# A change to a kernel

A Trainium2 kernel in raw Bass. Each change is traced through the code before it is run; then its result is given, and at the end why.

## The inputs

From the reference program:

~~~python
D_MODEL = 1024
BATCH = 1
SEQ = 256
DEPTH = 2
N_EVEN = (DEPTH + 1) // 2
N_ODD = DEPTH // 2
DN_ALPHA = (2.0 * DEPTH) ** 0.25
DN_BETA = (8.0 * DEPTH) ** -0.25
LN_EPS = 1e-5
NEG = -1e30
Q_BLOCK = 128
GM_WIDTH = D_MODEL // 2
GM_GROUPS = 4
GM_GROUP_DIM = GM_WIDTH // GM_GROUPS
GM_CHUNK = 128
MLA_HEADS = 8
MLA_NOPE = 64
MLA_ROPE = 32
MLA_V = 64
MLA_Q_RANK = D_MODEL // 4
MLA_KV_RANK = D_MODEL // 8
ROPE_BASE = 10000.0
AB_IN = 2 * GM_WIDTH + MLA_Q_RANK + MLA_KV_RANK + MLA_ROPE
AB_MIX = GM_WIDTH + MLA_HEADS * MLA_V
AB_SPLITS = (GM_WIDTH, 2 * GM_WIDTH, 2 * GM_WIDTH + MLA_Q_RANK,
             2 * GM_WIDTH + MLA_Q_RANK + MLA_KV_RANK)
NSA_HEADS = 16
NSA_GROUPS = 2
NSA_HPG = NSA_HEADS // NSA_GROUPS
NSA_DH = 64
NSA_CMP_LEN = 32
NSA_CMP_STRIDE = 16
NSA_CMP_HIDDEN = 256
NSA_SEL_LEN = 64
NSA_TOPK = 8
NSA_SEL_QBLOCK = 64
NSA_WINDOW = 512
NSA_BRANCHES = 3
NSA_KV = NSA_GROUPS * NSA_DH
C_MIX = NSA_HEADS * NSA_DH
NSA_FORCE = 1e4
MOE_GROUPS = 4
def setup_inputs(seed=0):
    out = dict(first_inputs(seed))
    for name, value in second_inputs(seed + 1).items():
        if name != "x":
            out[name + "_2"] = value
    return out
def setup_inputs(seed=0):
    import zlib
    import numpy as np
    out = dict(_drawn_inputs(seed))
    spreads = {}
    factors = {'ab_gm_ln_b': 7.038,
     'ab_mla_q_norm': 5.566,
     'ab_mla_kv_norm': 3.625,
     'c_cmp_pos': 3.972,
     'c_gate_b': 5.108,
     'moe_b_rg': 5.027,
     'moe_b_re': 5.488,
     'norm_mix_2': 7.652,
     'norm_ffn_2': 3.483,
     'attn_q_norm_2': 8.0,
     'attn_k_norm_2': 8.0,
     'moe_b_rg_2': 7.678,
     'moe_b_re_2': 6.547,
     'final_norm_2': 2.834}
    for name, (base, spread) in spreads.items():
        noise = np.random.default_rng([zlib.crc32(name.encode()), seed]).standard_normal(out[name].shape)
        drawn = base * np.exp(spread * noise) if base else spread * noise
        out[name] = __import__('jax').numpy.asarray(drawn.astype(out[name].dtype))
    for name, factor in factors.items():
        out[name] = (out[name] * factor).astype(out[name].dtype)
    return out
~~~

## The kernel

This version passes the check below. Parts that the changes do not touch are left out, as marked.

~~~python
from contextlib import ExitStack
import numpy as np
import concourse.bass as bass
from concourse import mybir
F32 = mybir.dt.float32
I32 = mybir.dt.int32
ALU = mybir.AluOpType
ACT = mybir.ActivationFunctionType
AX = mybir.AxisListType
P = 128
D = 1024
TOK = 256
TT = TOK // P
# ... lines 14 to 19 stand in the diff
NE = NG * EPG
CAP = 32
SIDE = P // CAP
ROUNDS = NE // SIDE
MAXPASS = TOK // CAP
START = 1
UNITS = 12
CREDIT = 4
XSLOTS = 2
RUN = 2048
FN1, FN2 = D // 4, D // 2
# ... lines 31 to 33 left out
class Phase:
    def __init__(self, kind, layer, fn=0):
        self.kind, self.layer, self.fn = kind, layer, fn
        self.slot0 = 0
        self.moe = 0
        self.xt = 0
        self.h = 0
        self.ln = 0
        self.rms = 0
    def slots(self):
        if self.kind == "moe":
            return ROUNDS * moe_slots(self.fn)
# ... lines 46 to 57 stand in the diff
        def sem(name):
            return ctx.enter_context(nc.semaphore(name))
        ring = sb("ring", [P, RING, SLOT])
        X = sb("X", [P, TT, D])
        XT = sb("XT", [P, KC, TOK])
# ... lines 63 to 65 left out
        mod = sb("mod", [P, 6 * D])
# ... lines 67 to 72 left out
        work = sb("work", [P, 11248])
# ... lines 74 to 78 left out
        before = sb("before", [P, P])
# ... lines 80 to 84 left out
        half = sb("half", [P, 64])
        extra_f = sb("extra_f", [P, 4])
        extra_i = sb("extra_i", [1, 4, 2], I32)
        acc = ctx.enter_context(nc.psum_tensor("acc", [P, TT, D], F32))
        pa = ctx.enter_context(nc.psum_tensor("pa", [P, 2, 512], F32))
        pb = ctx.enter_context(nc.psum_tensor("pb", [P, 2, 512], F32))
# ... lines 91 to 97 stand in the diff
        xt_ready = sem("xt_ready")
        vec = sem("vec_step")
# ... lines 100 to 112 left out
        S = {}
# ... lines 114 to 117 left out
        class Link:
            def __init__(self, eng, s):
                self.eng, self.s, self.n = eng, s, 0
            def __call__(self, ins):
# ... lines 122 to 134 stand in the diff
            def __init__(self, t):
                self.t, self.at = t, 0
            def take(self, *shape, rows=P):
                n = 1
                for s in shape:
                    n *= s
                v = self.t[0:rows, self.at:self.at + n]
                self.at += n
                assert self.at <= self.t.shape[1], (self.at, self.t.shape)
                if len(shape) == 1:
                    return v
                names = " ".join(f"d{i}" for i in range(len(shape)))
                return v.rearrange(f"p ({names}) -> p {names}", **{f"d{i}": s for i, s in enumerate(shape) if i})
# ... lines 148 to 153 left out
        def input_wait(eng, ph, t=TT - 1):
            if ph.h == 0:
                eng.wait_ge(x_loaded, 16)
                eng.wait_ge(consts, CONSTS)
            else:
                eng.wait_ge(h_ready, TT * (ph.h - 1) + t + 1)
        def transpose_tensor(pe, src, ph=None):
            for t in range(TT):
                if ph:
                    input_wait(pe, ph, t)
                dst = by_chunk((pa, pb)[t])
# ... lines 165 to 181 left out
        class Tally:
            def __init__(self):
                self.n = 0
# ... lines 185 to 188 left out
        def pow_pool(pool, cols, eps=None):
# ... lines 190 to 195 left out
            else:
                pool.sem_inc(eps_added, 1)
            nc.gpsimd.tensor_tensor(x, x, half[:, 0:cols.stop - cols.start], ALU.pow).then_inc(rstd_ready, 1)
# ... lines 199 to 205 left out
        def ln_vector(dve, ph, link, mixed=False):
            dve.wait_ge(ln_loaded, 32 * (ph.ln + 1))
            v = nc.vector
            for t in range(TT):
# ... lines 210 to 219 left out
                link(v.scalar_tensor_tensor(x, x, mv[:, 0:1], gain[:, :], ALU.subtract, ALU.mult))
                rstd_wait(dve)
# ... lines 222 to 228 stand in the diff
            nc.scalar.activation(to, x, ACT.Square, scale=float(D) ** -0.5, accum_out=stat[:, col:col + 1]).then_inc(squared, 1)
            act.wait_ge(squared, squares.next())
            act.sem_inc(ready, 1)
        def squares_scalar(act, first, to=junk):
# ... lines 233 to 235 left out
        def scale_vector(dve, ln, link, which):
            dve.wait_ge(ln_loaded, 32 * (ln + 1))
            link(nc.vector.scalar_tensor_tensor(shift[:, :], mod_of(which + 1), 1.0, gain[:, :], ALU.add, ALU.mult))
            dve.sem_inc(ln_used, 1)
        def modulate_vector(dve, link, which, t, h):
# ... lines 241 to 253 left out
            last.then_inc(h_ready, 1)
            dve.wait_ge(h_ready, h)
# ... lines 256 to 267 left out
        area = Area(work)
        m_xg = XT[:, :, 0:P]
# ... lines 270 to 272 left out
        m_silu = area.take(512)
        m_hh = area.take(512)
# ... lines 275 to 288 stand in the diff
        xfreed = sem("xslot_freed")
        by_run = sem("source_by_run")
# ... lines 291 to 295 left out
        def moe_names(ph):
            if ph.fn == FN1:
                return a["moe_w_gate"][ph.layer], a["moe_w_up"][ph.layer], a["moe_w_down"][ph.layer]
            return a["moe_w1_2"][ph.layer], a["moe_w3_2"][ph.layer], a["moe_w2_2"][ph.layer]
# ... lines 300 to 343 left out
        def router_vector(dve, ph, link):
# ... lines 345 to 358 left out
            v.tensor_tensor(m_g[1], lg, bc(gmax.unsqueeze(2), [P, TT, NG]), ALU.subtract).then_inc(rexp_in, 1)
# ... lines 360 to 383 left out
            link(v.tensor_reduce(extra_f[:, 2:3], pb[:, 1, 0:NE], AX.X, ALU.max))
            link(v.tensor_scalar(m_s[:, 8:12, :].rearrange("p a b -> p (a b)")[:, 0:MAXPASS - 1], thresh[:, :], extra_f[:, 2:3], None, ALU.is_lt))
            link(v.tensor_reduce(extra_f[:, 0:1], m_s[:, 8:12, :].rearrange("p a b -> p (a b)")[:, 0:MAXPASS - 1], AX.X, ALU.add))
# ... lines 387 to 400 stand in the diff
            n = moe_slots(ph.fn)
            n_down = ph.fn // P
            rows = SLOT // (2 * SIDE * ph.fn)
            for i in range(n):
                dst = slot_of(i)
                wait_free(i)
                if i < n - n_down:
                    for m, w in enumerate((gate, up)):
                        h = ph.fn // FN1
                        per = moe_slots(ph.fn) - n_down
                        src = w[ex].rearrange("j (h p c r) f -> h c p j (r f)", h=h, p=P, r=rows)[i * h // per, i % (per // h)]
                        sp.dma_start(dst[:, m * SLOT // 2:(m + 1) * SLOT // 2].rearrange("p (j f) -> p j f", j=SIDE), src).then_inc(fills(i), inc)
                else:
                    for m in range(2):
                        c = i - (n - n_down)
                        src = down[bass.ds(g * SIDE + m * 2, 2)].rearrange("j (h p c) f -> h c p j f", p=P, c=2)[c // 2, c % 2]
                        sp.dma_start(dst[:, m * SLOT // 2:(m + 1) * SLOT // 2].rearrange("p (j f) -> p j f", j=2), src).then_inc(fills(i), inc)
# ... lines 418 to 432 stand in the diff
                    s0 = 4 * half + 2 * m
                    for q in range(KC // 2):
                        k = half * KC // 2 + q
                        for j in range(SIDE):
                            if q == 0 and j % 2 == 0:
                                wait_full(s0 + j // 2)
                            at = j % 2 * RUN + q * fn
                            last = nc.tensor.matmul(hbank[m][j * CAP:(j + 1) * CAP, :], m_xg[:, k, j * CAP:(j + 1) * CAP],
                                                    slot_of(s0 + j // 2)[:, at:at + fn], start=(k == 0), stop=(k == KC - 1))
                    last.then_inc(free[0], 2 * free[1])
        def whole_down_tensor(pe, ph, wait_full, free, slot_of):
            n_down = ph.fn // P
            n_up = moe_slots(ph.fn) - n_down
            for c in range(n_down):
                for h in range(2):
                    for j in range(SIDE):
# ... lines 449 to 451 left out
                        at = j % 2 * RUN + c % 2 * D + h * 512
                        last = nc.tensor.matmul(pa[j * CAP:(j + 1) * CAP, h, :], m_ht[:, c, j * CAP:(j + 1) * CAP],
                                                slot_of(i)[:, at:at + 512], start=(c == 0), stop=(c == n_down - 1))
                if c % 2:
                    last.then_inc(free[0], 2 * free[1])
        def round_tensor(pe, ph, r, t, wait_full, free, slot_of, whole=False):
            fn = ph.fn
            rows = SLOT // (2 * SIDE * fn)
            n_down = fn // P
            n_up = moe_slots(fn) - n_down
            xg_ps = pa[:, :, :].rearrange("p a (k c) -> p (a k) c", c=P)
            hbank = (pb[:, 0, 0:fn], pb[:, 1, 0:fn])
# ... lines 464 to 478 left out
            pe.wait_ge(r["xg_copied"], 2 * (t + 1) + START)
            if whole:
# ... lines 481 to 493 stand in the diff
                hh = m_hh[:, c // 2 * FN1:(c // 2 + 1) * FN1].rearrange("p (f c) -> p f c", c=2)[:, :, c % 2]
                last = nc.tensor.transpose(pb[:, 0, c * P:(c + 1) * P], hh, ident[:, :])
            last.then_inc(r["ht_ps"], 1)
            pe.wait_ge(r["ht_copied"], t + 1 + START)
            if whole:
# ... lines 499 to 509 stand in the diff
                for h in range(2):
# ... lines 511 to 525 stand in the diff
            shape = [P, TT, SIDE, CAP]
            dve.wait_ge(r["rank_next"], t + START)
            dve.wait_ge(r["gathered"], t + START)
            one = m_p.rearrange("p t (j s) -> p t j s", j=SIDE)
            gated = m_pw.rearrange("p t (j s) -> p t j s", j=SIDE)
            v.tensor_tensor(one, bc(iota[:, :].unsqueeze(1).unsqueeze(1), shape),
                            bc(m_rank[:, :, ex].unsqueeze(3), shape), ALU.is_equal).then_inc(r["p_ready"], 1)
            dve.wait_ge(r["p_ready"], t + 1 + START)
            dve.wait_ge(r["pwt_ps"], t + START)
            v.tensor_tensor(gated, one, bc(m_w[:, :, ex].unsqueeze(3), shape), ALU.mult).then_inc(r["pw_ready"], 1)
            v.tensor_scalar(m_rank[:, :, ex], m_rank[:, :, ex], float(CAP), None, ALU.subtract).then_inc(r["rank_next"], 1)
            dve.wait_ge(r["gathered"], t + 1 + START)
            v.tensor_copy(m_xg[:, 4:8, :], pa[:, 1, :].rearrange("p (k c) -> p k c", c=P)).then_inc(r["xg_copied"], 1)
# ... lines 539 to 544 stand in the diff
            freed_all(dve)
# ... lines 546 to 577 stand in the diff
            unit = UNITS // n
            with pe.If(more > 0):
                pe.wait_ge(R[0]["y_copied"], 2 * ROUNDS * (ph.moe + 1) + START)
                with pe.Fori(0, more) as ps:
                    with pe.Fori(0, ROUNDS) as g:
# ... lines 583 to 594 stand in the diff
                eng.wait_ge(R[0]["added"], ROUNDS * (ph.moe + 1) + START)
            eng.wait_ge(extra_ready, ph.moe + 1)
            more = eng.value_load(extra_i[0:1, ph.moe, 0:1], min_val=0, max_val=MAXPASS - 1)
            base = eng.value_load(extra_i[0:1, ph.moe, 1:2], min_val=0, max_val=4 * (MAXPASS - 1))
            unit = UNITS // n
            with eng.If(more > 0):
                eng.wait_ge(R[0]["added"], ROUNDS * (ph.moe + 1) + START)
                eng.wait_ge(R[0]["rank_next"], ROUNDS * (ph.moe + 1) + START)
                with eng.Fori(0, more) as ps:
# ... lines 604 to 609 stand in the diff
                eng.wait_ge(R[1]["added"], (base + more) * ROUNDS + START)
        def tables_pool(pool, link):
# ... lines 612 to 614 left out
            g.memset(half[:, :], -0.5).then_inc(consts, 1)
# ... lines 616 to 630 left out
        MODC = 6 * D // 512
        CTXC = 2 * D // 512
        area = Area(work)
        area.at = 8208
# ... lines 635 to 639 left out
        part_copied, row_ps, row_copied, sel_ready = sem("part_copied"), sem("row_ps"), sem("row_copied"), sem("selectors_ready")
        work_free = sem("work_free")
        bias_loaded = sem("bias_loaded")
        rows_moved = [sem(f"rows_moved{i}") for i in range(2)]
        def rows_count(layer, n):
            done = 0
            for l in range(layer + 1):
                for m in range(n % 2, MODC if l < layer else n + 1, 2):
                    done += 32 if l == 0 and m < CTXC else 16
            return done
        def d_part(n, early):
            return work[:, 5120 + n % 2 * 512:5632 + n % 2 * 512] if n >= early else XT[:, 2 * (n % 2):2 * (n % 2) + 2, :].rearrange("p k c -> p (k c)")
        def w_mod_sync(sp, ph, layer):
# ... lines 653 to 659 stand in the diff
            nc.vector.memset(d_cond, 0.0).then_inc(cond_ready, 1)
# ... lines 661 to 669 left out
        def block_tensor(pe, ph, layer, n, early):
            if n == 0:
                pe.wait_ge(cond_silu, layer + 1)
            else:
# ... lines 674 to 680 stand in the diff
                    last = nc.tensor.matmul(d_bank[j * CAP:(j + 1) * CAP, :], d_cond[:, k, :], w[:, k, :], start=(r == 0), stop=(r == 1))
            last.then_inc(freed, 1)
        def block_scalar(act, ph, layer, n, early):
            act.wait_ge(freed, ph.slot_mod + n + 1)
            if n >= 2:
                act.wait_ge(rows_moved[n % 2], rows_count(layer, n - 2))
            nc.scalar.copy(d_part(n, early), d_bank).then_inc(part_copied, 1)
        def rows_pool(pool, layer, early):
            if layer:
                pool.wait_ge(row_ps, MODC + CTXC)
            pool.dma_start(mod_rows[64:64 + MODC, :], a["b_mod_2"][layer].rearrange("(n c) -> n c", c=512)).then_inc(bias_loaded, 16)
            for n in range(MODC):
                pool.wait_ge(part_copied, MODC * layer + n + 1)
                part = d_part(n, early)
                pool.dma_start(mod_rows[4 * n:4 * n + 4, :], part[0:P:CAP, :]).then_inc(rows_moved[n % 2], 16)
                if layer == 0 and n < CTXC:
                    pool.dma_start(mod_rows[48 + 4 * n:52 + 4 * n, :], part[1:P:CAP, :]).then_inc(rows_moved[n % 2], 16)
# ... lines 698 to 702 left out
        def mod_tensor(pe, ph):
            pe.wait_ge(bias_loaded, 16 * (ph.layer + 1))
            for n in (MODC - 2, MODC - 1):
                pe.wait_ge(rows_moved[n % 2], rows_count(ph.layer, n))
# ... lines 707 to 716 left out
        def mod_scalar(act, ph):
# ... lines 718 to 727 left out
            for i, n in enumerate(mod_blocks(ph)):
# ... lines 729 to 731 left out
                dst = mod[:, n * 512:(n + 1) * 512] if n < MODC else c_mod[:, (n - MODC) * 512:(n - MODC + 1) * 512]
                nc.scalar.copy(dst, mod_bank(i)).then_inc(row_copied, 1)
            if ph.layer == 0:
                squares_scalar(act, ph.x0 - TT, flat_xt)
        def weights_of(w, cols, kk, i):
# ... lines 737 to 743 stand in the diff
        area = Area(work)
        area.at = 6144
# ... lines 746 to 750 left out
        s_gated, s_out = sem("gated_inverse"), sem("heads_copied")
# ... lines 752 to 812 left out
        def att_vector(dve, ph, sp):
            n0, n = ph.att0, ph.natt
            v = nc.vector
            for i in range(n + 1):
# ... lines 817 to 831 left out
                if j >= 0:
# ... lines 833 to 836 left out
                    if sp["gate"]:
                        sums = sums.rearrange("p (t u) -> p t u", u=2)
                        v.tensor_tensor(sums, sums, sp["gate"](j), ALU.mult).then_inc(s_gated, 1)
                        dve.wait_ge(s_gated, j + 1)
                    for lo, k, width in sp["rows"]:
                        x = pair_rows(sp["e"][:, j % 2, :], lo, width)
                        last = v.tensor_tensor(x, x, bc(t_s[:, j % 2, k:k + 2].unsqueeze(2), [P, 2, width]), ALU.mult)
                    last.then_inc(s_norm, 1)
        def out_tensor(pe, ph, q0):
            pe.wait_ge(s_out, ph.out0 + ph.nout)
            for t in range(TT):
# ... lines 848 to 854 stand in the diff
                    if c == 3 and t == 1:
                        last.then_inc(freed, 1)
                if t == 0:
                    last.then_inc(mix_done, 1)
            last.then_inc(freed, 1)
            pe.wait_ge(freed, q0 + 2)
            pe.sem_inc(mix_done, 1)
        NH, HD, NKV = 16, 64, 4
        NKEY = 2 * TOK
        area = Area(work)
# ... lines 865 to 870 left out
        area.at = 8480
# ... lines 872 to 905 left out
        def gqa_tensor(pe, ph):
# ... lines 907 to 911 left out
            for k in range(KC):
# ... lines 913 to 919 stand in the diff
                    for h in range(2):
# ... lines 921 to 923 left out
                if k % 2:
                    last.then_inc(freed, 1)
# ... lines 926 to 928 left out
            pe.wait_ge(part_copied, MODC + G_EARLY)
# ... lines 930 to 962 left out
        def gqa_vector(dve, ph, link):
# ... lines 964 to 1025 left out
            own = keys[:, TT * NKV:, :]
# ... lines 1027 to 1035 left out
        area = Area(work)
# ... lines 1037 to 1104 left out
        GW = D // 2
        NGM = GW // P
        QR, KVR = D // 4, D // 8
        LAT = QR + KVR + ROPE
        AB_IN = 2 * GW + LAT
# ... lines 1110 to 1115 left out
        area = Area(work)
# ... lines 1117 to 1120 left out
        area.at = 8720
# ... lines 1122 to 1137 left out
        area = Area(work)
        area.at = 6144
# ... lines 1140 to 1182 left out
        def ab_tensor(pe, ph):
            transpose_tensor(pe, X, ph)
            pe.wait_ge(xt_ready, 2 * (ph.xt + 1))
            for k in range(KC):
# ... lines 1187 to 1193 stand in the diff
                                     start=(k == 0 and m % 2 == 0), stop=(k == KC - 1), skip_group_check=True)
                for t in range(TT):
                    lat = XT[:, k, t * P:(t + 1) * P]
                    nc.tensor.matmul(acc[:, t, 0:GW], lat, w[:, GW:2 * GW], **fl)
                    last = nc.tensor.matmul(acc[:, t, 512:512 + LAT], lat, w[:, 2 * GW:AB_IN], **fl)
                if k % 2:
                    last.then_inc(freed, 1)
# ... lines 1201 to 1230 left out
            for h in range(NM):
                for t in range(TT):
                    at = (h % 4) * TOK + t * P
                    nc.tensor.transpose(acc[0:HQ, h // 4, at:at + P], b_q[:, t, h, :], ident[:, :])
                    at = (h % 2) * TOK + t * P
# ... lines 1236 to 1272 left out
        def ab_vector(dve, ph, link):
# ... lines 1274 to 1297 left out
            junk = b_rot
# ... lines 1299 to 1361 left out
        SH, SG, SD = 16, 2, 64
        CL, CS = 32, 16
        NB = TOK // CS - CL // CS + 1
        HID = 256
        SQ = SH * SD
        C_IN = SQ + 6 * SG * SD + 3 * SH
        CC = CL * SD // P
# ... lines 1369 to 1374 left out
        area = Area(work)
# ... lines 1376 to 1398 left out
        def nsa_spec(extra=None):
# ... lines 1400 to 1406 left out
            def values(i, weights):
                pair, br = i // 2, i % 2
                g = 2 * pair // (SH // SG)
                dst = [acc[u * SD:(u + 1) * SD, 0, 0:TOK] for u in range(2)]
# ... lines 1411 to 1418 left out
            return dict(CAUSAL, scores=scores, values=values, masked=True, per_pair=2, extra=extra, out=XT,
                        pt=work[:, 9200:11248].rearrange("p (a c) -> p a c", a=2),
                        gate=lambda i: n_gate[:, :, (i % 2 + 1) * SH + i // 2 * 2:(i % 2 + 1) * SH + i // 2 * 2 + 2])
# ... lines 1422 to 1427 left out
        def nsa_pool(pool, ph):
            pool.wait_ge(phase_done, ph.i)
            for dst, src in ((n_w2[:, 0, :, :], a["c_w_ck2"][0].rearrange("(c p) n -> p c n", p=P)),
                             (n_w2[:, 1, :, :], a["c_w_cv2"][0].rearrange("(c p) n -> p c n", p=P)),
                             (n_pos, a["cmp_pos_cols"]), (n_gb, a["c_gate_b"][0].partition_broadcast(P))):
                pool.dma_start(dst, src).then_inc(small, 16)
            for dst, src in ((raw[:, :], a["cond"]), (early[:, :], a["norm_mix_2"][0].partition_broadcast(P)),
# ... lines 1435 to 1437 left out
                pool.dma_start(dst, src).then_inc(small, 16)
# ... lines 1439 to 1450 left out
            tile_pows(pool, None)
        def nsa_tensor(pe, ph):
# ... lines 1453 to 1459 stand in the diff
                w = w_of(k)
                end = dict(stop=(k == KC - 1), skip_group_check=True)
# ... lines 1462 to 1478 left out
            for k in range(KC):
                w = w_of(k)
                for t in range(TT):
                    last = nc.tensor.matmul(pa[:, t, 0:VW], XT[:, k, t * P:(t + 1) * P], w[:, C_IN - VW:C_IN], start=(k == 0), stop=(k == KC - 1))
                if k % 2:
                    last.then_inc(freed, 1)
# ... lines 1485 to 1491 stand in the diff
            pe.wait_ge(n_hcp, 1)
            for i in range(2):
# ... lines 1494 to 1553 left out
        def nsa_vector(dve, ph, link):
# ... lines 1555 to 1560 left out
            for i in range(2):
                for g in range(SG):
                    seen = pb[:, i, g * TOK:(g + 1) * TOK]
                    src = bass.AP(seen.tensor, seen.offset, [list(seen.ap[0]), [2, CC], [CS, NB]])
# ... lines 1565 to 1595 left out
            dve.sem_inc(n_pr, 1)
# ... lines 1597 to 1602 left out
        last_ph = plan[-1]
# ... lines 1604 to 1612 stand in the diff
                if ph.kind != "mod":
                    dict(ab=ab_sync, nsa=nsa_sync, gqa=gqa_sync, fourier=fourier_sync, moe=moe_sync)[ph.kind](sp, ph)
            for t in range(TT):
                if final:
                    sp.wait_ge(result_ready, t + 1)
                else:
                    sp.wait_ge(phase_done, len(plan))
# ... lines 1620 to 1622 left out
        def _(pool):
            tables_pool(pool, Link(pool, poo))
            for ph in plan:
                if ph.kind == "moe":
# ... lines 1627 to 1635 left out
                    tile_pows(pool, None if ph.fn == FN1 else RMS_EPS, context_pow if before_gqa else None)
                elif ph.kind != "mod":
                    dict(ab=ab_pool, nsa=nsa_pool, gqa=gqa_pool, fourier=fourier_pool)[ph.kind](pool, ph)
            if final:
                gain_pool(pool, last_ph.ln + 1, a["final_norm_2"])
# ... lines 1641 to 1648 stand in the diff
                    pe.sem_inc(s, START)
            for ph in plan:
# ... lines 1651 to 1656 left out
        def _(act):
            for ph in plan:
                if ph.kind == "moe":
                    if ph.fn == FN2:
                        squares_scalar(act, ph.x0 - TT)
                    if ph.fn == FN1:
                        by_run_scalar(act, ph, 0)
                    transpose_scalar(act, ph.xt, XT)
# ... lines 1665 to 1671 stand in the diff
                squares_scalar(act, last_ph.x0)
        @block.vector
        def _(dve):
# ... lines 1675 to 1678 left out
            for ph in plan:
# ... lines 1680 to 1686 stand in the diff
                        ln_vector(dve, ph, link)
# ... lines 1688 to 1690 left out
                elif ph.kind != "mod":
                    dict(ab=ab_vector, nsa=nsa_vector, gqa=gqa_vector, fourier=fourier_vector)[ph.kind](dve, ph, link)
                dve.sem_inc(phase_done, 1)
                if ph.i + 1 < len(plan) and ph.fn == FN1 and plan[ph.i + 1].kind == "mod":
                    dve.sem_inc(x_ready, TT)
            if final:
                dve.wait_ge(ln_loaded, 32 * (last_ph.ln + 2))
                for t in range(TT):
                    rstd_wait(dve)
# ... lines 1700 to 1706 stand in the diff
        ph.i = i
        block1 = kind in ("ab", "nsa") or fn == FN1
        if not block1 and kind != "mod":
            h += 1
        ph.narrow = sum(q.fn == FN1 for q in plan)
        ph.slot0, ph.moe, ph.xt, ph.h, ph.ln, ph.att0, ph.out0, ph.masked0 = slot, moe, xt, h, ln, att, out_, masked
        ph.natt = {"ab": 4, "nsa": 16, "gqa": 16}.get(kind, 0)
        ph.slot_mod = slot + {"nsa": 6, "gqa": 4}.get(kind, 0)
        ph.rows0 = rows
        rows += {0: 16, 1: 12}[layer] if kind == "mod" else 0
        ph.nout = {"ab": 5, "nsa": 8, "gqa": 8, "fourier": 2}.get(kind, 0)
        small += 16 * {"ab": 0, "nsa": 9, "moe": 0, "gqa": 0, "fourier": 0, "mod": 0}[kind]
        ph.small = small
# ... lines 1720 to 1726 left out
        ph.lnh = h
        h += block1
        ph.mix = mix
# ... lines 1730 to 1732 left out
        ph.x0 = x
# ... lines 1734 to 1781 left out
~~~

## The check

Each version is built for the chip and then run in the instruction-level simulator with its race detector on. The run must end, and the outputs must be finite and agree with the reference within bounds. A version can fail by a data race, a semaphore race, a deadlock, NaN or inf, wrong values, a read of memory that it has not written, or a refusal by the build. The simulator fills memory that was never written with NaN and refuses most reads of bytes that still belong to an earlier tile. The race detector takes semaphore waits and drains, with what follows from them, as order. Queue order serves between TensorE's matmuls and transposes, except in the row-tile case below; on another engine it does not order a compute instruction's write after an earlier compute instruction's read, whatever the distance. It also counts as data races, when nothing orders them, two engines on one PSUM bank and 32-partition quadrant, reads included; two matmuls from different row tiles of one tiling mode into one bank and quadrant; and two Pool instructions in which different Q7 cores both read or both write the same 16 partitions, the cores being counted from each operand's start partition. A wait on an engine's compute instruction covers its earlier compute instructions. Most reads of SBUF or PSUM bytes last written under another tensor's name are refused, padding included.

## Change 1, to the kernel above

~~~diff
--- before.py
+++ after.py
@@ -14,6 +14,7 @@
 KC = D // P
 NEG = -1e30
 RING = 6
+DEEP = 9
 SLOT = 4096
 FILL = 32
 NG, EPG = 4, 8
@@ -46,12 +47,35 @@
         return {"ab": 6, "nsa": 20, "mod": 0, "gqa": 18, "fourier": 2}[self.kind]
 def run_parts(fn, i):
     if fn == FN1:
-        return [(0, i, 0), (1, i, 0)] if i < SIDE else [(2, 2 * (i - SIDE), 0), (2, 2 * (i - SIDE) + 1, 0)]
+        return [(i // 2, 2 * (i % 2), 0), (i // 2, 2 * (i % 2) + 1, 0)]
     half, w, pair = (i // 4, i // 2 % 2, i % 2) if i < 8 else ((i - 8) // 2, 2, i % 2)
     return [(w, 2 * pair, half), (w, 2 * pair + 1, half)]
+class Place:
+    def __init__(self, slot, use, after):
+        self.slot, self.use, self.after = slot, use, after
+def ring_places(plan):
+    places = []
+    last = {}
+    uses = [0] * DEEP
+    for ph in plan:
+        if ph.kind == "moe":
+            own = sorted(range(RING), key=lambda i: last.get(i, -1))
+            lent = list(range(RING, DEEP))
+            order = own[:4] + lent + own[4:] if ph.fn == FN1 else own[:4] + lent[:2] + own[4:] + lent[2:]
+            for i in lent:
+                last.pop(i, None)
+        else:
+            order = sorted(range(RING), key=lambda i: last.get(i, -1))
+        for n in range(ph.slots()):
+            i = order[n % len(order)]
+            uses[i] += 1
+            places.append(Place(i, uses[i], last.get(i)))
+            last[i] = len(places) - 1
+    return places
 def moe_slots(fn):
     return (2 * D * fn * SIDE + fn * D * SIDE) // (P * SLOT)
 def build_model(nc, a, out, plan):
+    at = ring_places(plan)
     with ExitStack() as ctx:
         def sb(name, shape, dt=F32):
             return ctx.enter_context(nc.sbuf_tensor(name, shape, dt))
@@ -91,7 +115,7 @@
         x_loaded = sem("x_loaded")
         select_loaded = sem("select_loaded")
         consts = sem("consts")
-        full = [sem(f"slot{i}_full") for i in range(RING)]
+        full = [sem(f"slot{i}_full") for i in range(DEEP)]
         freed = sem("slot_freed")
         h_ready = sem("h_ready")
         xt_ps = sem("xt_ps")
@@ -122,13 +146,18 @@
                 self.n += 1
                 ins.then_inc(self.s, 1)
                 self.eng.wait_ge(self.s, self.n)
+        def slot(q):
+            i = at[q].slot
+            return ring[:, i, :] if i < RING else lent[i - RING]
         def slot_wait(eng, q):
-            eng.wait_ge(full[q % RING], FILL * (q // RING + 1))
+            eng.wait_ge(full[at[q].slot], FILL * at[q].use)
+        def slot_free(sp, q):
+            if at[q].after is not None:
+                sp.wait_ge(freed, at[q].after + 1)
         def slot_fill(sp, q, parts):
-            if q >= RING:
-                sp.wait_ge(freed, q - RING + 1)
+            slot_free(sp, q)
             for dst, src in parts:
-                sp.dma_start(dst, src).then_inc(full[q % RING], 16)
+                sp.dma_start(dst, src).then_inc(full[at[q].slot], 16)
         def bc(v, shape):
             return v.to_broadcast(shape)
         class Area:
@@ -222,7 +251,7 @@
                 v.scalar_tensor_tensor(x, x, stat[:, 32 + t:33 + t], shift[:, :], ALU.mult, ALU.add).then_inc(h_ready, 1)
                 dve.wait_ge(h_ready, TT * ph.lnh + t + 1)
             dve.sem_inc(ln_used, 1)
-        junk = work[:, 9200:9200 + D]
+        junk = work[:, 0:D]
         def mod_of(i):
             return mod[:, i * D:(i + 1) * D]
         def square_scalar(act, x, col, to=junk, ready=var_ready):
@@ -275,14 +304,14 @@
         m_ht = area.take(4, P)
         m_yg = XT[:, :, P:TOK]
         m_log = area.take(TT, 4 + NE)
-        m_lt = work[0:NG + NE, 9200 + D:9200 + D + TOK]
+        m_lt = m_silu[0:NG + NE, 0:TOK]
         m_rank = area.take(TT, NE)
         m_w = area.take(TT, NE)
         m_a = area.take(TT, NE)
         m_t = [area.take(TT, NE) for _ in range(4)]
         m_g = [area.take(TT, NG) for _ in range(3)]
         m_s = area.take(16, TT)
-        xring = area.take(XSLOTS, SLOT)
+        lent = [area.take(SLOT), area.take(SLOT), mod[:, 0:SLOT]]
         R = [{n: sem(f"{n}{k}") for n in (
             "p_ready", "pw_ready", "rank_next", "gathered", "xg_copied", "pwt_ps", "pwt_copied", "silu_done", "hh_ready", "ht_ps", "ht_copied", "y_copied", "added")} for k in ("", "_x")]
         xfull = [sem(f"xslot{i}_full") for i in range(XSLOTS)]
@@ -387,14 +416,26 @@
             link(v.tensor_copy(extra_i[0:1, ph.moe, :], extra_f[0:1, 0:2]))
             link(v.tensor_tensor(extra_f[:, 1:2], extra_f[:, 1:2], extra_f[:, 0:1], ALU.add))
             dve.sem_inc(extra_ready, 1)
-        def whole_sync(sp, ph, g, wait_free, fills, slot_of):
-            gate, up, down = moe_names(ph)
+        def whole_sync(sp, ph, g):
+            names = moe_names(ph)
             for i in range(moe_slots(ph.fn)):
-                dst = slot_of(i)
-                wait_free(i)
+                q = ph.slot0 + g * moe_slots(ph.fn) + i
+                if at[q].after is None and at[q].slot >= RING:
+                    lent_wait(sp, ph, at[q].slot)
+                parts = []
                 for m, (w, j, half) in enumerate(run_parts(ph.fn, i)):
-                    src = (gate, up, down)[w][bass.ds(g * SIDE + j, 1)].rearrange("j (h p r) f -> h p j (r f)", h=ph.fn // FN1, p=P)[half]
-                    sp.dma_start(dst[:, m * RUN:(m + 1) * RUN].rearrange("p (j f) -> p j f", j=1), src).then_inc(fills(i), FILL // 2)
+                    src = names[w][g * SIDE + j].rearrange("(h p r) f -> h p (r f)", h=ph.fn // FN1, p=P)[half]
+                    parts.append((slot(q)[:, m * RUN:(m + 1) * RUN], src))
+                slot_fill(sp, q, parts)
+        def lent_wait(sp, ph, i):
+            mixer = plan[ph.i - 1]
+            if i == DEEP - 1 and ph.fn == FN2:
+                sp.wait_ge(h_ready, TT * ph.h)
+            else:
+                sp.wait_ge(s_out, mixer.out0 + mixer.nout)
+                if mixer.kind in ("nsa", "gqa"):
+                    for n in (MODC - 2, MODC - 1):
+                        sp.wait_ge(rows_moved[n % 2], rows_count(mixer.kind == "gqa", n))
         def round_sync(sp, ph, g, wait_free, fills, slot_of, inc):
             gate, up, down = moe_names(ph)
             ex = bass.ds(g * SIDE, SIDE)
@@ -418,15 +459,15 @@
         def whole_up_tensor(pe, ph, wait_full, free, slot_of, hbank):
             fn = ph.fn
             if fn == FN1:
-                for k in range(KC):
-                    for m in range(2):
+                for m in range(2):
+                    for k in range(KC):
                         for j in range(SIDE):
-                            if k == 0 and m == 0:
-                                wait_full(j)
-                            w = slot_of(j)[:, (m * KC + k) * fn:(m * KC + k + 1) * fn]
-                            last = nc.tensor.matmul(hbank[m][j * CAP:(j + 1) * CAP, :], m_xg[:, k, j * CAP:(j + 1) * CAP], w,
-                                                    start=(k == 0), stop=(k == KC - 1))
-                last.then_inc(free[0], SIDE * free[1])
+                            if k == 0 and j % 2 == 0:
+                                wait_full(2 * m + j // 2)
+                            at = j % 2 * RUN + k * fn
+                            last = nc.tensor.matmul(hbank[m][j * CAP:(j + 1) * CAP, :], m_xg[:, k, j * CAP:(j + 1) * CAP],
+                                                    slot_of(2 * m + j // 2)[:, at:at + fn], start=(k == 0), stop=(k == KC - 1))
+                    last.then_inc(free[0], 2 * free[1])
                 return
             for half in range(2):
                 for m in range(2):
@@ -481,13 +522,13 @@
                 whole_up_tensor(pe, ph, wait_full, free, slot_of, hbank)
             for c in range(0 if whole else n_up):
                 wait_full(c)
-                slot = slot_of(c).rearrange("p (m j r f) -> p m j r f", m=2, j=SIDE, r=rows)
+                held = slot_of(c).rearrange("p (m j r f) -> p m j r f", m=2, j=SIDE, r=rows)
                 for q in range(rows):
                     k = c * rows + q
                     for m in range(2):
                         for j in range(SIDE):
                             last = nc.tensor.matmul(hbank[m][j * CAP:(j + 1) * CAP, :], m_xg[:, k, j * CAP:(j + 1) * CAP],
-                                                    slot[:, m, j, q, :], start=(k == 0), stop=(k == KC - 1))
+                                                    held[:, m, j, q, :], start=(k == 0), stop=(k == KC - 1))
                 last.then_inc(*free)
             pe.wait_ge(r["hh_ready"], t + 1 + START)
             for c in range(n_down):
@@ -499,11 +540,11 @@
                 whole_down_tensor(pe, ph, wait_full, free, slot_of)
             for c in range(0 if whole else n_down):
                 wait_full(n_up + c)
-                slot = slot_of(n_up + c).rearrange("p (j f) -> p j f", j=SIDE)
+                held = slot_of(n_up + c).rearrange("p (j f) -> p j f", j=SIDE)
                 for h in range(2):
                     for j in range(SIDE):
                         last = nc.tensor.matmul(pa[j * CAP:(j + 1) * CAP, h, :], m_ht[:, c, j * CAP:(j + 1) * CAP],
-                                                slot[:, j, h * 512:(h + 1) * 512], start=(c == 0), stop=(c == n_down - 1))
+                                                held[:, j, h * 512:(h + 1) * 512], start=(c == 0), stop=(c == n_down - 1))
                 last.then_inc(*free)
             pe.wait_ge(r["y_copied"], 2 * (t + 1) + START)
             for tt in range(TT):
@@ -511,15 +552,15 @@
                     last = nc.tensor.matmul(acc[:, tt, h * 512:(h + 1) * 512], m_pwt[:, tt * P:(tt + 1) * P],
                                             m_yg[:, 4 * h:4 * h + 4, :], start=False, stop=True, skip_group_check=True)
             last.then_inc(r["added"], 1)
-        def round_scalar(act, ph, r, t, freed_up, freed_all):
+        def round_scalar(act, ph, r, t, freed_gate, freed_all):
             fn = ph.fn
             act.wait_ge(r["gathered"], t + 1 + START)
             nc.scalar.copy(m_xg[:, 0:4, :], pa[:, 0, :].rearrange("p (k c) -> p k c", c=P)).then_inc(r["xg_copied"], 1)
-            freed_up(act)
+            freed_gate(act)
             nc.scalar.activation(m_silu[:, 0:fn], pb[:, 0, 0:fn], ACT.Silu).then_inc(r["silu_done"], 1)
             freed_all(act)
             nc.scalar.copy(m_yg[:, 0:4, :], pa[:, 0, :].rearrange("p (k c) -> p k c", c=P)).then_inc(r["y_copied"], 1)
-        def round_vector(dve, ph, r, t, g, freed_all):
+        def round_vector(dve, ph, r, t, g, freed_up, freed_all):
             fn = ph.fn
             v = nc.vector
             ex = bass.ds(g * SIDE, SIDE)
@@ -539,6 +580,7 @@
             dve.wait_ge(r["pwt_ps"], t + 1 + START)
             v.tensor_copy(m_pwt, pb[:, 1, 0:TOK]).then_inc(r["pwt_copied"], 1)
             dve.wait_ge(r["silu_done"], t + 1 + START)
+            freed_up(dve)
             v.tensor_tensor(m_hh[:, 0:fn], m_silu[:, 0:fn], pb[:, 1, 0:fn], ALU.mult).then_inc(r["hh_ready"], 1)
             dve.wait_ge(r["ht_ps"], t + 1 + START)
             v.tensor_copy(m_ht[:, 0:fn // P, :], pb[:, 0, 0:fn].rearrange("p (c s) -> p c s", s=P)).then_inc(r["ht_copied"], 1)
@@ -546,32 +588,29 @@
             v.tensor_copy(m_yg[:, 4:8, :], pa[:, 1, :].rearrange("p (k c) -> p k c", c=P)).then_inc(r["y_copied"], 1)
         def moe_sync(sp, ph):
             n = moe_slots(ph.fn)
-            with sp.Fori(0, ROUNDS) as g:
-                def wait_free(i):
-                    sp.wait_ge(freed, ph.slot0 + g * n + i - RING + 1)
-                whole_sync(sp, ph, g, wait_free, lambda i: full[(ph.slot0 + i) % RING],
-                           lambda i: ring[:, (ph.slot0 + i) % RING, :])
+            for g in range(ROUNDS):
+                whole_sync(sp, ph, g)
             sp.wait_ge(extra_ready, ph.moe + 1)
             more = sp.value_load(extra_i[0:1, ph.moe, 0:1], min_val=0, max_val=MAXPASS - 1)
             base = sp.value_load(extra_i[0:1, ph.moe, 1:2], min_val=0, max_val=4 * (MAXPASS - 1))
             unit = UNITS // n
             with sp.If(more > 0):
+                sp.wait_ge(freed, ph.slot0 + ROUNDS * n)
                 with sp.Fori(0, more) as ps:
                     with sp.Fori(0, ROUNDS) as g:
                         t = (base + ps) * ROUNDS + g
                         def wait_free(i):
                             sp.wait_ge(xfreed, t * UNITS + (CREDIT + unit * (i + 1 - XSLOTS)))
                         round_sync(sp, ph, g, wait_free, lambda i: xfull[i % XSLOTS],
-                                   lambda i: xring[:, i % XSLOTS, :], 16 * unit)
+                                   lambda i: ring[:, i % XSLOTS, :], 16 * unit)
+                sp.wait_ge(xfreed, (base + more) * (ROUNDS * UNITS) + CREDIT)
         def moe_tensor(pe, ph):
             n = moe_slots(ph.fn)
             router_tensor(pe, ph)
-            with pe.Fori(0, ROUNDS) as g:
-                def wait_full(i):
-                    q = ph.slot0 + i
-                    pe.wait_ge(full[q % RING], g * (FILL * (n // RING)) + FILL * (q // RING + 1))
-                round_tensor(pe, ph, R[0], g + ROUNDS * ph.moe, wait_full, (freed, 1),
-                             lambda i: ring[:, (ph.slot0 + i) % RING, :], whole=True)
+            for g in range(ROUNDS):
+                q = ph.slot0 + g * n
+                round_tensor(pe, ph, R[0], g + ROUNDS * ph.moe, lambda i: slot_wait(pe, q + i), (freed, 1),
+                             lambda i: slot(q + i), whole=True)
             pe.wait_ge(extra_ready, ph.moe + 1)
             more = pe.value_load(extra_i[0:1, ph.moe, 0:1], min_val=0, max_val=MAXPASS - 1)
             base = pe.value_load(extra_i[0:1, ph.moe, 1:2], min_val=0, max_val=4 * (MAXPASS - 1))
@@ -583,12 +622,13 @@
                         t = (base + ps) * ROUNDS + g
                         def wait_full(i):
                             pe.wait_ge(xfull[i % XSLOTS], t * (FILL * UNITS // XSLOTS) + 32 * unit * (i // XSLOTS + 1))
-                        round_tensor(pe, ph, R[1], t, wait_full, (xfreed, unit), lambda i: xring[:, i % XSLOTS, :])
+                        round_tensor(pe, ph, R[1], t, wait_full, (xfreed, unit), lambda i: ring[:, i % XSLOTS, :])
         def moe_other(eng, ph, body, last=False):
             n = moe_slots(ph.fn)
             up = n - ph.fn // P
-            with eng.Fori(0, ROUNDS) as g:
+            for g in range(ROUNDS):
                 body(R[0], g + ROUNDS * ph.moe, g,
+                     lambda e: e.wait_ge(freed, ph.slot0 + g * n + up - 2),
                      lambda e: e.wait_ge(freed, ph.slot0 + g * n + up),
                      lambda e: e.wait_ge(freed, ph.slot0 + g * n + n))
             if last:
@@ -604,6 +644,7 @@
                     with eng.Fori(0, ROUNDS) as g:
                         t = (base + ps) * ROUNDS + g
                         body(R[1], t, g,
+                             lambda e: e.wait_ge(xfreed, t * UNITS + (CREDIT + unit * up)),
                              lambda e: e.wait_ge(xfreed, t * UNITS + (CREDIT + unit * up)),
                              lambda e: e.wait_ge(xfreed, t * UNITS + (CREDIT + UNITS)))
             if last:
@@ -653,7 +694,7 @@
             w = a["w_mod_2"][layer]
             for n in range(MODC):
                 q = ph.slot_mod + n
-                dst = ring[:, q % RING, :].rearrange("p (k c) -> p k c", k=KC)
+                dst = slot(q).rearrange("p (k c) -> p k c", k=KC)
                 src = w[:, n * 512:(n + 1) * 512].rearrange("(k p) c -> p k c", p=P)
                 slot_fill(sp, q, [(dst[:, 0:4, :], src[:, 0:4, :]), (dst[:, 4:8, :], src[:, 4:8, :])])
         def cond_vector(dve, layer):
@@ -674,7 +715,7 @@
                 pe.wait_ge(part_copied, MODC * layer + n)
             q = ph.slot_mod + n
             slot_wait(pe, q)
-            w = ring[:, q % RING, :].rearrange("p (k c) -> p k c", k=KC)
+            w = slot(q).rearrange("p (k c) -> p k c", k=KC)
             for r in range(2):
                 for j in range(SIDE):
                     k = SIDE * r + j
@@ -737,7 +778,7 @@
             return w[i * kk * P:(i + 1) * kk * P, cols].rearrange("(k p) c -> p k c", p=P)
         def stream_sync(sp, w, q0, n, kk, width):
             for i in range(n):
-                dst = ring[:, (q0 + i) % RING, 0:kk * width].rearrange("p (k c) -> p k c", k=kk)
+                dst = slot(q0 + i)[:, 0:kk * width].rearrange("p (k c) -> p k c", k=kk)
                 src = weights_of(w, slice(0, width), kk, i)
                 h = kk // 2
                 slot_fill(sp, q0 + i, [(dst[:, 0:h, :], src[:, 0:h, :]), (dst[:, h:kk, :], src[:, h:kk, :])])
@@ -848,7 +889,7 @@
                 for c in range(KC):
                     if t == 0 and c % 4 == 0:
                         slot_wait(pe, q0 + c // 4)
-                    w = ring[:, (q0 + c // 4) % RING, :].rearrange("p (k c) -> p k c", k=4)[:, c % 4, :]
+                    w = slot(q0 + c // 4).rearrange("p (k c) -> p k c", k=4)[:, c % 4, :]
                     for h in range(2):
                         last = nc.tensor.matmul(acc[:, t, h * 512:(h + 1) * 512], XT[:, c, t * P:(t + 1) * P], w[:, h * 512:(h + 1) * 512],
                                                 start=(c == 0), stop=(c == KC - 1))
@@ -913,7 +954,7 @@
                 q = ph.slot0 + k // 2
                 if k % 2 == 0:
                     slot_wait(pe, q)
-                w = ring[:, q % RING, 0:3072].rearrange("p (k c) -> p k c", k=2)[:, k % 2, :]
+                w = slot(q)[:, 0:3072].rearrange("p (k c) -> p k c", k=2)[:, k % 2, :]
                 for t in range(TT):
                     fl = dict(start=(k == 0), stop=(k == KC - 1))
                     lat = XT[:, k, t * P:(t + 1) * P]
@@ -1187,7 +1228,7 @@
                 q = ph.slot0 + k // 2
                 if k % 2 == 0:
                     slot_wait(pe, q)
-                w = ring[:, q % RING, 0:2 * AB_IN].rearrange("p (k c) -> p k c", k=2)[:, k % 2, :]
+                w = slot(q)[:, 0:2 * AB_IN].rearrange("p (k c) -> p k c", k=2)[:, k % 2, :]
                 fl = dict(start=(k == 0), stop=(k == KC - 1), skip_group_check=True)
                 for m in range(NGM):
                     nc.tensor.matmul(pa[:, m // 2, (m % 2) * TOK:(m % 2 + 1) * TOK], w[:, m * P:(m + 1) * P], XT[:, k, :],
@@ -1453,7 +1494,7 @@
             transpose_tensor(pe, X, ph)
             pe.wait_ge(xt_ready, 2 * (ph.xt + 1))
             def w_of(k):
-                return ring[:, (ph.slot0 + k // 2) % RING, 0:2 * C_IN].rearrange("p (k c) -> p k c", k=2)[:, k % 2, :]
+                return slot(ph.slot0 + k // 2)[:, 0:2 * C_IN].rearrange("p (k c) -> p k c", k=2)[:, k % 2, :]
             for k in range(KC):
                 if k % 2 == 0:
                     slot_wait(pe, ph.slot0 + k // 2)
@@ -1485,7 +1526,7 @@
             pe.wait_ge(n_ftr, 1)
             for i in range(2):
                 slot_wait(pe, ph.slot0 + 4 + i)
-                w = ring[:, (ph.slot0 + 4 + i) % RING, :].rearrange("p (c n) -> p c n", c=CC)
+                w = slot(ph.slot0 + 4 + i).rearrange("p (c n) -> p c n", c=CC)
                 for c in range(CC):
                     last = nc.tensor.matmul(pb[0:SG * NB, i, 0:HID], n_ft[:, i, c, :], w[:, c, :], start=(c == 0), stop=(c == CC - 1))
                 last.then_inc(freed, 1)
@@ -1604,9 +1645,6 @@
         final = last_ph.kind not in ("ab", "nsa") and last_ph.fn != FN1
         @block.sync
         def _(sp):
-            if plan[0].kind == "moe":
-                for s in full:
-                    sp.sem_inc(s, FILL)
             sp.dma_start(X[:, :, :], a["x"].rearrange("(t p) d -> p t d", p=P)).then_inc(x_loaded, 16)
             sp.dma_start(select[:, :], a["mod_select"]).then_inc(select_loaded, 16)
             for ph in plan:
@@ -1641,8 +1679,6 @@
                 tile_pows(pool, RMS_EPS)
         @block.tensor
         def _(pe):
-            if plan[0].kind == "moe":
-                pe.sem_inc(freed, RING)
             pe.sem_inc(xfreed, CREDIT)
             for r in R:
                 for s in r.values():
@@ -1665,7 +1701,7 @@
                     if ph.fn == FN1:
                         by_run_scalar(act, ph, 1)
                     router_scalar(act, ph)
-                    moe_other(act, ph, lambda r, t, g, up, every: round_scalar(act, ph, r, t, up, every))
+                    moe_other(act, ph, lambda r, t, g, gate, up, every: round_scalar(act, ph, r, t, gate, every))
                 else:
                     dict(ab=ab_scalar, nsa=nsa_scalar, mod=mod_scalar, gqa=gqa_scalar, fourier=fourier_scalar)[ph.kind](act, ph)
             if final:
@@ -1680,7 +1716,7 @@
                 if ph.kind == "moe":
                     transpose_vector(dve, ph.xt, XT)
                     router_vector(dve, ph, link)
-                    moe_other(dve, ph, lambda r, t, g, up, every: round_vector(dve, ph, r, t, g, every), last=True)
+                    moe_other(dve, ph, lambda r, t, g, gate, up, every: round_vector(dve, ph, r, t, g, up, every), last=True)
                     if ph.i + 1 < len(plan) and plan[ph.i + 1].kind == "mod":
                         dve.sem_inc(work_free, 1)
                     if ph.fn == FN1:
@@ -1700,7 +1736,7 @@
                     nc.vector.scalar_tensor_tensor(X[:, t, :], X[:, t, :], stat[:, 32 + t:33 + t], gain[:, :], ALU.mult, ALU.mult).then_inc(result_ready, 1)
 def make_plan(kinds):
     plan = []
-    slot = RING if kinds[0][0] == "moe" else 0
+    slot = 0
     moe = xt = h = ln = small = att = out_ = masked = rows = mix = x = 0
     for i, (kind, layer, fn) in enumerate(kinds):
         ph = Phase(kind, layer, fn)
~~~

### Trace

1. Hunks in order.
- `DEEP = 9` gives nine slot semaphores.
- `run_parts` gets a new FN1 layout; `Place` and `ring_places` assign slots.
- `slot`, `slot_wait`, `slot_free` and `slot_fill` go through `at`.
- `junk` moves to `work[:, 0:D]`, and `m_lt` moves onto `m_silu`.
- `xring` goes; `lent` takes its 8192 columns of `work` plus `mod[:, 0:SLOT]`.
- `whole_sync` is unrolled, and `lent_wait` is new.
- FN1's up loop runs m before k; the silu wait splits into gate and up.
- `round_tensor` renames its local `slot` to `held`.
- Main rounds become Python loops; extra passes use ring slots 0 and 1, with two SP waits.
- Mixers read `slot(q)`; the first-phase credits go and `slot` starts at 0.

2. Slot counts. FN1: (2·1024·256·4 + 256·1024·4)/524288 = 6, with 4 up and 2 down. FN2: 12, with 8 up and 4 down. ROUNDS = 8, so the phases take 48 and 96 places. `ring_places` walks the plan and numbers places as q does, from 0. Each use adds 2×16 = 32 = FILL to its slot's semaphore, and `slot_wait` asks `FILL * at[q].use`. The counts agree.

3. Does the new FN1 layout match its readers? Slots 0 and 1 give `(0, 0..1)` and `(0, 2..3)`, the gate. Slots 2 and 3 give the up weights, and slots 4 and 5 the down weights of j 0..1 and 2..3. The reader uses `slot_of(2 * m + j // 2)` at `j % 2 * RUN + k * fn`. For m=1, j=3, k=7 that is slot 3, columns 2048+1792 to 4096. The source rearrangement `(h p r) f` with r=8 puts row p·8+k at k·256, as before. Down keeps pairs in slots 4 and 5, r=2, and `c % 2 * D` still fits. The line choosing `i` in the down loop is not printed; its slot contents did not change.

4. Freed counts. FN1: +2 after m=0, +2 after m=1, +2 after down c=1, total 6. FN2: halves give 2, 4, 6, 8, then 10 and 12. The gate wait `up - 2` is 2 for FN1, when gate is complete, and 6 for FN2, which comes after half 1, m=0: gate complete again. ACT then reads `pb[:, 0]` while TensorE still writes `pb[:, 1]`: separate 2 KiB banks, which the Trainium skill's PSUM page calls clean. DVE reads `pb[:, 1]` after `freed_up(dve)`. The transposes into `pb[:, 0]` wait for `hh_ready`, which follows `silu_done`. No bank is shared.

5. Is a start flag harmed by swapping m and k? Each (m, j) group has its own bank and quadrant, one `start` at k=0, and TensorE issues in order. Groups stay separate.

6. Could a slot be refilled early? `slot_free` waits `freed >= after + 1`, with `after` the place that last used that slot. TensorE frees in q order. In a moe phase the tenth place returns to the first of nine slots and waits for that place. Consumption needs at most two slots at a time in `whole_up_tensor`, and nine can be resident, so no cycle forms. A following mixer takes the six ring slots sorted by last use; its frees are all earlier places. Closed.

7. First use of a lent slot in a phase: `last.pop` makes `after` None and `lent_wait` takes over. FN1 order is own four, then 6, 7, 8, so SP stops on its fifth fill until `s_out` reaches `out0 + nout`. Can the mixer reach that without a later SP fill? Its weights, out weights included, carry lower q and are issued already. FN2 puts slot 8 after all own slots and waits `TT * ph.h`; `input_wait` for t=1 asks the same value. That needs only mixer fills and gains. No deadlock shown.

8. Bytes under slots 6 and 7. The printed takes give 512·3 + 72 + 64·3 + 256 + 24 + 32 = 2112 columns; three unprinted lines precede them, probably 768. `lent` takes exactly what `xring` took, so space is unchanged. These columns cover mixer areas such as nsa's `pt` at 9200. The PE reads of such data come before the heads are copied, hence before `s_out`. The mod rows use `d_part` at 5120 and `d_cond` from 8208; `rows_moved` for the last two n covers both parities, with layer 0 for nsa and 1 for gqa. Whether anything else in a mixer reads `work` after `s_out` is on unprinted lines.

9. Slot 8 is mod chunks 0 to 3. In FN2, the shift `mod_of(3)` is at 3072 to 4096. It would be read in `modulate_vector`, whose `last.then_inc(h_ready, 1)` precedes the SP wait. The scale at 4096 and gate at 5120 lie outside. The next mod phase rewrites `mod` from ACT, which passed `freed_all` of the last round, so PE's reads are over. For FN1 the shift, scale and gate are not in `mod` yet, since the mod phase follows nsa's moe, and the first fill of slot 8 in the phase waits for `s_out`. Ordered.

10. Work after a moe phase: DVE's `moe_other(..., last=True)` waits `added`, then `work_free` and `phase_done`. Those come after PE's last reads of the lent slots.

11. Does `junk` at 0 to 1024 hit live data? In FN2 `squares_scalar` runs on X after the mixer; `m_p`, `m_pw`, `m_pwt` and `m_silu` are written later, behind `h_ready`, which needs those squares. ACT waits `squared` after each. At the end, X is final only after `added`. In mod layer 0 the target is `flat_xt`. The target used in fourier or gqa is not printed; an overlap with their area at column 0 cannot be settled.

12. `m_lt` in `m_silu`, 36 rows by 256: the router finishes with it before the first `silu`, since rounds need routing ranks. `junk` overlaps columns of it but precedes it through `h_ready`. Same tensor name, so no refusal on the name.

13. Extra passes. SP waits `freed >= slot0 + 48` or 96 before ring 0 and 1 are overwritten, so main rounds are done. Fill i waits `CREDIT + unit*(i-1)`; FN1, t=0, i=0 gives 2, already met by 4. PE waits 64 per use of an xslot, three per round = 192. The end wait is (base+more)·96 + 4, exactly what PE posts, so the next mixer's fills are safe.

14. Removed credits: `sem_inc(s, FILL)` and `sem_inc(freed, RING)` went with the `slot = RING` start; a first moe phase now starts at use 1 and free 0. Consistent.

15. Names: `at` as a local in the tensor functions does not touch the closure in `slot`. `lent` inside `ring_places` is its own local. The lambdas over q and g are called in their own trip. No build fault shows.

16. Forecast: no fault follows from the printed lines. The riskiest new access is the weight DMA into `work` while a mixer is still finishing, closed by `sp.wait_ge(s_out, mixer.out0 + mixer.nout)` with the `rows_moved` waits. The residual danger is a race on unprinted users of `work` or `junk`. A pass is expected.

Verdict before the run: it passes the check (chance of passing: 73 in 100).

### Result

The version passed the check.

## Why change 1 passed

A near version failed with a data race:

~~~text
RaceCondition: Single-core race (core 0)
WRITE(work) without proper synchronization with prior op READ(work) that updates rows_moved1 to 128, but this WRITE only waited on rows_moved1 >= 112. Both are SDMA packets (numbered per (queue, engine) ring, over the whole run, in the order their producers registered them): prior is packets on SWDGE queue 0 (qPoolDynamic) engines 12,13,14,15 (#37 on engine 0); current is packets on HWDGE queue of SP (qSPDynamicHW) engines 0,1,2,3,4,5,6,7,8,9,10,11,12,13,14,15 (#159 on engine 0): different DMA queues, and nothing but a waited semaphore orders packets across queues. Remedy: wait the earlier DMA [cut]
[cut]
~~~

From that version to this one:

~~~diff
--- before.py
+++ after.py
@@ -434,4 +434,7 @@
             else:
                 sp.wait_ge(s_out, mixer.out0 + mixer.nout)
+                if mixer.kind in ("nsa", "gqa"):
+                    for n in (MODC - 2, MODC - 1):
+                        sp.wait_ge(rows_moved[n % 2], rows_count(mixer.kind == "gqa", n))
         def round_sync(sp, ph, g, wait_free, fills, slot_of, inc):
             gate, up, down = moe_names(ph)
@@ -520,5 +523,5 @@
             for c in range(0 if whole else n_up):
                 wait_full(c)
-                slot = slot_of(c).rearrange("p (m j r f) -> p m j r f", m=2, j=SIDE, r=rows)
+                held = slot_of(c).rearrange("p (m j r f) -> p m j r f", m=2, j=SIDE, r=rows)
                 for q in range(rows):
                     k = c * rows + q
@@ -526,5 +529,5 @@
                         for j in range(SIDE):
                             last = nc.tensor.matmul(hbank[m][j * CAP:(j + 1) * CAP, :], m_xg[:, k, j * CAP:(j + 1) * CAP],
-                                                    slot[:, m, j, q, :], start=(k == 0), stop=(k == KC - 1))
+                                                    held[:, m, j, q, :], start=(k == 0), stop=(k == KC - 1))
                 last.then_inc(*free)
             pe.wait_ge(r["hh_ready"], t + 1 + START)
@@ -538,9 +541,9 @@
             for c in range(0 if whole else n_down):
                 wait_full(n_up + c)
-                slot = slot_of(n_up + c).rearrange("p (j f) -> p j f", j=SIDE)
+                held = slot_of(n_up + c).rearrange("p (j f) -> p j f", j=SIDE)
                 for h in range(2):
                     for j in range(SIDE):
                         last = nc.tensor.matmul(pa[j * CAP:(j + 1) * CAP, h, :], m_ht[:, c, j * CAP:(j + 1) * CAP],
-                                                slot[:, j, h * 512:(h + 1) * 512], start=(c == 0), stop=(c == n_down - 1))
+                                                held[:, j, h * 512:(h + 1) * 512], start=(c == 0), stop=(c == n_down - 1))
                 last.then_inc(*free)
             pe.wait_ge(r["y_copied"], 2 * (t + 1) + START)
~~~

The change lends work columns to the MoE weight ring, so SP's weight DMAs land where the preceding mixer kept its mod-row parts. The easiest break is a Pool DMA still reading `d_part` there.

The near version had only `sp.wait_ge(s_out, mixer.out0 + mixer.nout)`. Its message names a WRITE(work) on SP's queue against a READ(work) on SWDGE queue 0 that takes rows_moved1 to 128, while only 112 had been waited for.

From the code, MODC = 12 and CTXC = 4. `rows_count(0, 11)` is 2·32 + 4·16 = 128 and `rows_count(0, 9)` is 112. So the reader is the layer 0, n = 11 DMA `mod_rows[4 * n:4 * n + 4, :], part[0:P:CAP, :]`. The 112 is the wait in `block_scalar`, `rows_count(layer, n - 2)`, likely inherited through `s_out`. That wait protects the buffer's previous use, not block 11's own read. By `d_part`, the buffer is `work[:, 5632:6144]`. It lies inside lent slot 6 wherever the unprinted first takes end: the assert in `take` leaves them at most 11248 - 8192 - 2112 = 944 columns, so the slot starts between 2112 and 3056 and spans 4096.

The added loop waits `rows_count(mixer.kind == "gqa", n)` for n = 10 and 11, one per parity, so SP waits for the full 128. The deciding rule is in the message: nothing but a waited semaphore orders packets across queues. The DMA page agrees. The `slot` to `held` renames have no part in the race.

On a chip. No chip run of this version is shown, and a pass in the simulator leaves that open.

The trace in hindsight. The forecast was right. Step 8 decided it: it named `d_part` at 5120 and closed the mod rows by `rows_moved` for both parities, though it did not say why `s_out` alone would not cover them. The near run confirms that the wait is needed. 

Step 8's "probably 768" was a guess, and its users of `work` after `s_out` are left out. Step 11's fourier and gqa targets, step 12's order of the router against the first silu, and the index line of the down loop (steps 3 and 6) also rest on left-out lines. The pass settles these doubts for the simulated plan only. Whether the extra passes of step 13 executed is not shown.

To carry over. When a DMA is given a buffer that an earlier phase used, list every DMA that read it and wait for that DMA's own completion count, per semaphore parity; a later compute semaphore may carry only an earlier count.
